# A change to a kernel

A Trainium2 kernel in Tile. Each change is traced through the code before it is run; then its result is given, and at the end why.

## The inputs

From the reference program:

~~~python
D_MODEL = 1024
BATCH = 1
SEQ = 512
DEPTH = 2
HEAD_DIM = 64
HG_HEADS = 4
HG_WIDTH = HG_HEADS * HEAD_DIM
HG_CHUNK = 64
ATT_HEADS = 8
ATT_KV_HEADS = 2
ATT_WIDTH = ATT_HEADS * HEAD_DIM
ATT_KV_WIDTH = ATT_KV_HEADS * HEAD_DIM
WINDOW = 128
ROPE_THETA = 10000.0
SG_GROUPS = 4
SG_WIDTH = SG_GROUPS * HEAD_DIM
SG_CHUNK = 128
MIX_WIDTH = HG_WIDTH + ATT_WIDTH + SG_WIDTH
IN_SPLITS = (HG_WIDTH, HG_WIDTH, HG_WIDTH, HG_WIDTH,
             ATT_WIDTH, ATT_KV_WIDTH, ATT_KV_WIDTH,
             SG_WIDTH, SG_WIDTH)
IN_WIDTH = sum(IN_SPLITS)
D_FF = 2816
PLE_DIM = 256
N_NORMS = 8
EPS = 1e-6
MASK_VALUE = -1e30
LB_FLOOR = 1e-30
kernel_name = "hybrid_hgrn2_swa_sink_sgu_macaron"
_drawn_inputs = setup_inputs
def setup_inputs(seed: int = 0) -> dict:
    key = jax.random.key(seed)
    ks = jax.random.split(key, 20)
    def nrm(k, shape, scale):
        return jax.random.normal(k, shape, jnp.float32) * scale
    x = nrm(ks[0], (BATCH, SEQ, D_MODEL), 1.0)
    p = nrm(ks[1], (DEPTH, BATCH, SEQ, PLE_DIM), 1.0)
    positions = (jnp.arange(SEQ, dtype=jnp.int32)[None, :]
                 + jax.random.randint(ks[2], (BATCH, 1), 0, 1024, dtype=jnp.int32))
    return {
        "x": x,
        "p": p,
        "positions": positions,
        "norm_gains": 1.0 + nrm(ks[3], (DEPTH, N_NORMS, D_MODEL), 0.05),
        "w_in": nrm(ks[4], (DEPTH, D_MODEL, IN_WIDTH), D_MODEL ** -0.5),
        "w_out": nrm(ks[5], (DEPTH, MIX_WIDTH, D_MODEL), MIX_WIDTH ** -0.5),
        "ffn1_gate_up": nrm(ks[6], (DEPTH, D_MODEL, 2 * D_FF), D_MODEL ** -0.5),
        "ffn1_down": nrm(ks[7], (DEPTH, D_FF, D_MODEL), D_FF ** -0.5),
        "ffn2_gate_up": nrm(ks[8], (DEPTH, D_MODEL, 2 * D_FF), D_MODEL ** -0.5),
        "ffn2_down": nrm(ks[9], (DEPTH, D_FF, D_MODEL), D_FF ** -0.5),
        "hgrn_lb_logits": nrm(ks[10], (DEPTH, HG_WIDTH), 0.5),
        "hgrn_norm_gain": 1.0 + nrm(ks[11], (DEPTH, HEAD_DIM), 0.05),
        "attn_sinks": nrm(ks[12], (DEPTH, ATT_HEADS), 0.5),
        "sg_ln_gain": 1.0 + nrm(ks[13], (DEPTH, SG_WIDTH), 0.05),
        "sg_spatial_w": nrm(ks[14], (DEPTH, SG_GROUPS, SG_CHUNK, SG_CHUNK), SG_CHUNK ** -0.5),
        "sg_spatial_b": 1.0 + nrm(ks[15], (DEPTH, SG_GROUPS, SG_CHUNK), 0.1),
        "ple_proj": nrm(ks[16], (DEPTH, PLE_DIM, D_MODEL), PLE_DIM ** -0.5),
        "ple_gate": nrm(ks[17], (DEPTH, D_MODEL, D_MODEL), D_MODEL ** -0.5),
    }
def setup_inputs(seed=0):
    import zlib
    import numpy as np
    out = dict(_drawn_inputs(seed))
    spreads = {}
    factors = {'attn_sinks': 7.766, 'sg_ln_gain': 3.297, 'hgrn_norm_gain': 3.585}
    for name, (base, spread) in spreads.items():
        noise = np.random.default_rng([zlib.crc32(name.encode()), seed]).standard_normal(out[name].shape)
        drawn = base * np.exp(spread * noise) if base else spread * noise
        out[name] = __import__('jax').numpy.asarray(drawn.astype(out[name].dtype))
    for name, factor in factors.items():
        out[name] = (out[name] * factor).astype(out[name].dtype)
    return out
~~~

## The kernel

This version passes the check below.

~~~python
import math
from contextlib import ExitStack
import numpy as np
import concourse.bass as bass
import concourse.tile as tile
from concourse import mybir
from concourse._compat import with_exitstack
F32 = mybir.dt.float32
F32R = mybir.dt.float32r
I32 = mybir.dt.int32
U8 = mybir.dt.uint8
BF16 = mybir.dt.bfloat16
AF = mybir.ActivationFunctionType
ALU = mybir.AluOpType
AX = mybir.AxisListType
PSUM = bass.MemoryType.PSUM
P = 128
D = 1024
S = 512
NT = S // P
KD = D // P
DFF = 2816
KF = DFF // P
EPS = 1e-6
NLEV = 7
TINY = 1e-30
CUT = 2.0 ** -60
ALL = slice(None)
def shape_constants():
    c = {}
    c["c_ident"] = np.eye(P, dtype=np.float32)
    rot = np.zeros((P, P), np.float32)
    for b in range(0, P, 64):
        for d in range(32):
            rot[b + d + 32, b + d] = -1.0
            rot[b + d, b + d + 32] = 1.0
    c["c_rot"] = rot
    inv = (np.float64(10000.0) ** (-(np.arange(32, dtype=np.float32)) / np.float32(32)).astype(np.float64)).astype(np.float32)
    c["c_inv"] = np.tile(inv, 4).reshape(P, 1)
    spans = np.zeros((P, 8, P), np.float32)
    lmask = np.zeros((P, NLEV, 64), np.float32)
    tt = np.arange(P)
    for lv in range(NLEV):
        s = 64 >> lv
        for t in range(P):
            mid = t // (2 * s) * 2 * s + s
            if t >= mid:
                spans[mid:t + 1, lv, t] = 1.0
            else:
                spans[t + 1:mid, lv, t] = 1.0
        second = tt[(tt // s) % 2 == 1]
        for i, t in enumerate(second):
            base = t // (2 * s) * 2 * s
            lmask[base:base + s, lv, i] = 1
    spans[:, 7, :] = (tt[:, None] <= tt[None, :])
    c["c_spans"] = spans.reshape(P, 8 * P)
    c["c_lmask"] = lmask.reshape(P, NLEV * 64)
    band = np.full((P, 2 * P), -1e30, np.float32)
    for q in range(P):
        band[q, q + 1:q + P + 1] = 0.0
    c["c_band"] = band
    c["c_triu"] = np.triu(np.ones((P, P), np.float32))
    hm = np.zeros((P, 2), np.float32)
    hm[:64, 0] = 1.0
    hm[64:, 1] = 1.0
    c["c_hm"] = hm
    return c
@with_exitstack
def kernel_body(ctx: ExitStack, tc: tile.TileContext, a: dict, out: bass.AP, phases=None):
    nc = tc.nc
    seq = phases or [(l, f) for l in range(2) for f in ("ffn1", "mix", "ffn2", "ple")]
    const = ctx.enter_context(tc.tile_pool(name="const", bufs=1))
    hpool = ctx.enter_context(tc.tile_pool(name="hpool", bufs=1))
    hT_pool = ctx.enter_context(tc.tile_pool(name="hT", bufs=4))
    wpool = ctx.enter_context(tc.tile_pool(name="w", bufs=5))
    small = ctx.enter_context(tc.tile_pool(name="small", bufs=8))
    psum = ctx.enter_context(tc.tile_pool(name="psum", bufs=2, space=PSUM))
    bpool = ctx.enter_context(tc.tile_pool(name="boundary", bufs=1))
    upool = ctx.enter_context(tc.tile_pool(name="tiles", bufs=1))
    U_BUFS = {"l": 25, "o": 4, "t": 9, "r": 5}
    def ctile(name, shape, dt=F32, bufs=1):
        return const.tile(shape, dt, tag=name, name=name, bufs=bufs)
    PS_BUFS = {"pg": 2, "pm": 4, "pt": 2}
    def ps(name, tag):
        return psum.tile([P, 512], F32, tag=tag, name=name, bufs=PS_BUFS[tag])
    def ut(name, tag, dt=F32):
        return upool.tile([P, 512], dt, tag=tag, name=name, bufs=U_BUFS[tag])
    def bt(name):
        return ut(name, "r")
    def sm(name, w=1, tag="n"):
        return small.tile([P, 8], F32, tag="sm" + tag, name=name)[:, :w]
    def load_const(name, src, shape=None, dt=F32):
        t = ctile(name, shape or list(src.shape), dt)
        nc.sync.dma_start(t[:], src)
        return t
    ident = load_const("ident", a["c_ident"])
    h = []
    for t in range(NT):
        ht = hpool.tile([P, D], F32, tag=f"h{t}", name=f"h{t}")
        nc.sync.dma_start(ht[:], a["x"][0, t * P:(t + 1) * P, :])
        h.append(ht)
    mhalf = ctile("mhalf", [P, 8])
    nc.vector.memset(mhalf[:], -0.5)
    WST = 2
    lo_turn = [0]
    LOMOD = 1000
    def split_lo(out_, in_, hi):
        lo_turn[0] += 1
        eng = nc.gpsimd if lo_turn[0] % LOMOD == 1 else nc.vector
        eng.tensor_tensor(out=out_, in0=in_, in1=hi.bitcast(F32), op=ALU.subtract)
    def load_w(view, k=None, utag=None):
        st = wpool.tile([P, 1024], F32, tag="wst", name="wst", bufs=WST)
        nc.sync.dma_start(st[:].rearrange("p (a b) -> p a b", a=k) if k else st[:], view)
        if utag:
            his = [ut("uwh", utag, F32R) for _ in range(2)]
            los = [ut("uwl", utag, F32R) for _ in range(2)]
            for n in range(2):
                nc.scalar.copy(his[n][:], st[:, n * 512:(n + 1) * 512])
                split_lo(los[n][:], st[:, n * 512:(n + 1) * 512], his[n][:])
            return lambda c, w=512: (his[c // 512][:, c % 512:c % 512 + w], los[c // 512][:, c % 512:c % 512 + w])
        hi = wpool.tile([P, 1024], F32R, tag="whi", name="whi")
        lo = wpool.tile([P, 1024], F32R, tag="wlo", name="wlo")
        nc.scalar.copy(hi[:], st[:])
        split_lo(lo[:], st[:], hi[:])
        return lambda c, w=512: (hi[:, c:c + w], lo[:, c:c + w])
    def pow_mhalf(v, w=1, tag="n"):
        r = sm("r", w, tag)
        nc.gpsimd.tensor_tensor(out=r, in0=v, in1=mhalf[:, :w], op=ALU.pow)
        return r
    HN = [slice(0, 512), slice(512, 1024)]
    def load_gain(l, i):
        g = []
        for n in range(2):
            g.append(bpool.tile([P, 512], F32, tag="gain", name=f"gain{l}{i}{n}", bufs=4))
            nc.sync.dma_start(g[n][:], a["norm_gains"][l, i:i + 1, HN[n]].to_broadcast([P, 512]))
        return g
    def post_tile(t, parts, g, scale):
        sums = sm("ssq", 2)
        tmp = [bt("tmp") for _ in range(2)]
        v = sm("v")
        for n in range(2):
            nc.scalar.activation(tmp[n][:], parts[n], AF.Square, accum_out=sums[:, n:n + 1])
            if n:
                nc.vector.tensor_scalar(out=v, in0=sums[:, 0:1], scalar1=sums[:, 1:2], scalar2=D * EPS, op0=ALU.add, op1=ALU.add)
            nc.vector.scalar_tensor_tensor(out=tmp[n][:], in0=parts[n], scalar=scale, in1=g[n][:],
                                           op0=ALU.mult, op1=ALU.mult)
        r = pow_mhalf(v)
        for n in range(2):
            nc.vector.scalar_tensor_tensor(out=h[t][:, HN[n]], in0=tmp[n][:], scalar=r, in1=h[t][:, HN[n]],
                                     op0=ALU.mult, op1=ALU.add)
    def new_hT(name):
        his = [hT_pool.tile([P, 4, S], F32R, tag="hT", name=f"{name}h{i}") for i in range(2)]
        los = [hT_pool.tile([P, 4, S], F32R, tag="hT", name=f"{name}l{i}") for i in range(2)]
        return his, los
    def pre_tile(t, g, hT):
        his, los = hT
        ss = sm("ss", 2)
        hn = [bt("hn") for _ in range(2)]
        for n in range(2):
            nc.scalar.activation(hn[n][:], h[t][:, HN[n]], AF.Square, accum_out=ss[:, n:n + 1])
        v = sm("v")
        nc.vector.tensor_scalar(out=v, in0=ss[:, 0:1], scalar1=ss[:, 1:2], scalar2=D * EPS, op0=ALU.add, op1=ALU.add)
        r = pow_mhalf(v)
        for n in range(2):
            nc.vector.scalar_tensor_tensor(out=hn[n][:], in0=h[t][:, HN[n]], scalar=r, in1=g[n][:], op0=ALU.mult, op1=ALU.mult)
        for q in range(2):
            pt = ps("ptr", "pt")
            for j in range(4):
                nc.tensor.transpose(pt[:, j * P:(j + 1) * P], hn[q][:, j * P:(j + 1) * P], ident[:])
            p3 = pt[:].rearrange("p (j s) -> p j s", j=4)
            hi = his[q][:, :, t * P:(t + 1) * P]
            nc.scalar.copy(hi, p3)
            nc.vector.tensor_tensor(out=los[q][:, :, t * P:(t + 1) * P], in0=p3, in1=hi.bitcast(F32), op=ALU.subtract)
    def split_ps(pt, name, tag):
        hi, lo = ut(name + "h", tag, F32R), ut(name + "l", tag, F32R)
        nc.scalar.copy(hi[:], pt)
        nc.vector.tensor_tensor(out=lo[:], in0=pt, in1=hi[:].bitcast(F32), op=ALU.subtract)
        return hi, lo
    def mm3(acc, lhs, rhs, first, last):
        (lh, ll), (rh, rl) = lhs, rhs
        nc.tensor.matmul(acc, lh, rh, start=first, stop=False)
        nc.tensor.matmul(acc, lh, rl, start=False, stop=False)
        nc.tensor.matmul(acc, ll, rh, start=False, stop=last)
    def cut(pair, sl):
        return pair[0][:, sl], pair[1][:, sl]
    def hT_k(hT, k, tok):
        return hT[0][k // 4][:, k % 4, tok], hT[1][k // 4][:, k % 4, tok]
    def tsl(t):
        return slice(t * P, (t + 1) * P)
    TAIL = 3
    chains = []
    HALVES = [slice(0, 256), slice(256, 512)]
    def ffn(l, w_gu, w_down, i, ends, hook):
        def load_gu(mp):
            w = {}
            for q in range(2):
                for gu in range(2):
                    c0 = gu * DFF + mp * 256
                    w[gu, q] = load_w(w_gu[q * 512:(q + 1) * 512, c0:c0 + 256].rearrange("(k p) c -> p k c", p=P), 4)
            return w
        w = load_gu(0)
        yield
        hT = hTs[i]
        gT = [None] * KF
        for mp in range(KF // 2):
            parts = HALVES if mp == 0 else [slice(0, 512)]
            tags = [("pg", "pm"), ("pm", "pt")][mp % 2]
            acc = {(m, gu): ps(f"gu{m}{gu}", tags[m]) for m in range(2) for gu in range(2)}
            for tok in parts:
                for m in range(2):
                    for gu in range(2):
                        for k in range(KD):
                            mm3(acc[m, gu][:, tok], w[gu, k // 4]((k % 4) * 256 + m * P, P),
                                hT_k(hT, k, tok), k == 0, k == KD - 1)
                    if tok.stop == 512:
                        gT[mp * 2 + m] = ut("g", "l")
                        sg = ut("sg", "r")
                        nc.scalar.activation(sg[:], acc[m, 0][:], AF.Silu)
                        nc.vector.tensor_tensor(out=gT[mp * 2 + m][:], in0=acc[m, 1][:], in1=sg[:], op=ALU.mult)
            if mp + 1 < KF // 2:
                w = load_gu(mp + 1)
        hook()
        gpost, npre = ends()
        ORD = {0: "pt", 1: "pg", 2: "pm", 3: "pm"}
        accs = {(t, n): ps(f"acc{t}{n}", ORD[t]) for t in range(NT) for n in range(2)}
        ws, gs = {}, {}
        for k in range(KF):
            ws[k] = load_w(w_down[k * P:(k + 1) * P, :])
            gh, gl = ut("gh", "t", F32R), ut("gl", "t", F32R)
            nc.scalar.copy(gh[:], gT[k][:])
            nc.vector.tensor_tensor(out=gl[:], in0=gT[k][:], in1=gh[:].bitcast(F32), op=ALU.subtract)
            gs[k] = gh, gl
            if k < KF - TAIL:
                for t in range(NT):
                    for n in range(2):
                        mm3(accs[t, n][:], cut(gs[k], tsl(t)), ws[k](n * 512), k == 0, False)
        for t in range(NT):
            tail = [(n, k) for n in range(2) for k in range(KF - TAIL, KF)]
            for n, k in (sorted(tail, key=lambda x: x[1]) if t == NT - 1 else tail):
                mm3(accs[t, n][:], cut(gs[k], tsl(t)), ws[k](n * 512), False, k == KF - 1)
        for t in range(NT):
            chains.append((t, [accs[t, n][:] for n in range(2)], gpost, 16.0, npre))
    def ple(l, i, ends):
        wp = [load_w(a["ple_proj"][l, k * P:(k + 1) * P, :], utag="l") for k in range(2)]
        raw = [ut("praw", "r") for _ in range(2)]
        for j in range(2):
            nc.sync.dma_start(raw[j][:].rearrange("p (t c) -> p t c", t=2),
                              a["p"][l, 0, j * 256:(j + 1) * 256, :].rearrange("(t p) c -> p t c", p=P))
        pT = []
        for k in range(2):
            pt = ps("ppT", "pm")
            for t in range(NT):
                nc.tensor.transpose(pt[:, tsl(t)], raw[t // 2][:, (t % 2) * 256 + k * P:(t % 2) * 256 + (k + 1) * P], ident[:])
            pT.append(split_ps(pt[:], "pT", "t"))
        wg = [load_w(a["ple_gate"][l, k * P:(k + 1) * P, :], utag="l" if k < 3 else None) for k in range(KD)]
        yield
        hT = hTs[i]
        gpost, npre = ends()
        for t in range(NT):
            pj = [ps("pj", "pm") for n in range(2)]
            gt = [ps("gate", "pg") for n in range(2)]
            for n in range(2):
                for k in range(2):
                    mm3(pj[n][:], cut(pT[k], tsl(t)), wp[k](n * 512), k == 0, k == 1)
            ks = list(range(KD)) if t < NT - 1 else [3, 4, 5, 6, 7, 0, 1, 2]
            steps = [(n, k) for n in range(2) for k in ks]
            if t == NT - 1:
                steps = [(n, k) for k in ks[:5] for n in range(2)] + [(n, k) for n in range(2) for k in ks[5:]]
            for n, k in steps:
                mm3(gt[n][:], hT_k(hT, k, tsl(t)), wg[k](n * 512), k == ks[0], k == ks[-1])
            ys = []
            for n in range(2):
                y = ut("y", "t")
                nc.scalar.activation(y[:], gt[n][:], AF.Sigmoid)
                nc.vector.tensor_tensor(out=y[:], in0=pj[n][:], in1=y[:], op=ALU.mult)
                ys.append(y[:])
            if t < NT - 1:
                post_tile(t, ys, gpost, 32.0)
                npre(t)
        chains.append((NT - 1, ys, gpost, 32.0, npre))
    mixers = any(f == "mix" for _, f in seq)
    C = {}
    def mix_setup():
        for n in ("rot", "hm", "band", "inv"):
            C[n] = load_const(n, a["c_" + n])
        C["lmask"] = ctile("lmask", [P, NLEV * 64], U8)
        lm = ut("lmst", "r")
        nc.sync.dma_start(lm[:, :NLEV * 64], a["c_lmask"])
        nc.vector.tensor_copy(C["lmask"][:], lm[:, :NLEV * 64])
        C["spans"] = ctile("spans", [P, 8 * P], F32R)
        for i in range(2):
            st = ut("spst", "r")
            nc.sync.dma_start(st[:], a["c_spans"][:, i * 512:(i + 1) * 512])
            nc.vector.tensor_copy(C["spans"][:, i * 512:(i + 1) * 512], st[:])
        lb = ctile("lb", [P, 8, 4])
        lg = ctile("lg", [P, 4])
        nc.sync.dma_start(lg[:].rearrange("p (l c) -> p l c", l=2), a["hgrn_lb_logits"].rearrange("l (c p) -> p l c", p=P))
        mx, e, sm_, pr = ctile("lbm", [P, 2]), ctile("lbe", [P, 4]), ctile("lbs", [P, 2]), ctile("lbp", [P, 4])
        nc.vector.tensor_tensor(out=mx[:], in0=lg[:, 0:2], in1=lg[:, 2:4], op=ALU.max)
        for l in range(2):
            nc.vector.tensor_tensor(out=e[:, 2 * l:2 * l + 2], in0=lg[:, 2 * l:2 * l + 2], in1=mx[:], op=ALU.subtract)
        pl = nc.scalar.preload_act_table_set("natural_log_exp_and_others")
        with tc.issue_after(tc.keep_in_program_order(pl).ins):
            nc.scalar.activation(e[:], e[:], AF.Exp)
            nc.vector.tensor_tensor(out=sm_[:], in0=e[:, 0:2], in1=e[:, 2:4], op=ALU.add)
            nc.vector.reciprocal(sm_[:], sm_[:])
            for l in range(2):
                nc.vector.tensor_tensor(out=pr[:, 2 * l:2 * l + 2], in0=e[:, 2 * l:2 * l + 2], in1=sm_[:], op=ALU.mult)
            LB, A_, CC, CA, KD_, OM, T0, T1 = (lb[:, i, :] for i in range(8))
            nc.vector.tensor_tensor(out=LB[:, 0:2], in0=pr[:, 0:2], in1=pr[:, 0:2], op=ALU.subtract)
            nc.vector.tensor_tensor(out=LB[:, 2:4], in0=pr[:, 0:2], in1=pr[:, 2:4], op=ALU.add)
            nc.vector.tensor_tensor(out=LB[:, 2:4], in0=LB[:, 2:4], in1=pr[:, 0:2], op=ALU.subtract)
            nc.vector.tensor_scalar(out=T0, in0=LB, scalar1=TINY, scalar2=None, op0=ALU.max)
            nc.vector.tensor_tensor(out=KD_, in0=T0, in1=LB, op=ALU.subtract)
            nc.vector.tensor_scalar(out=T1, in0=T0, scalar1=1.0 / CUT, scalar2=1.0, op0=ALU.mult, op1=ALU.min)
            nc.vector.tensor_scalar(out=T0, in0=T0, scalar1=CUT, scalar2=None, op0=ALU.max)
            nc.scalar.activation(T0, T0, AF.Ln)
            nc.scalar.activation(T1, T1, AF.Ln)
            nc.vector.tensor_tensor(out=A_, in0=T0, in1=T1, op=ALU.add)
            nc.vector.tensor_scalar(out=OM, in0=LB, scalar1=-1.0, scalar2=1.0, op0=ALU.mult, op1=ALU.add)
            nc.vector.tensor_scalar(out=CC, in0=OM, scalar1=CUT, scalar2=None, op0=ALU.max)
            nc.scalar.activation(CC, CC, AF.Ln)
            nc.vector.tensor_tensor(out=CA, in0=CC, in1=A_, op=ALU.subtract)
        C["lb"] = dict(A=A_, c=CC, cA=CA, kd=KD_, om=OM)
        pi = ut("pi", "r", I32)
        nc.sync.dma_start(pi[:], a["positions"].to_broadcast([P, S]))
        ang = ut("ang", "r")
        nc.vector.tensor_copy(ang[:], pi[:])
        nc.vector.tensor_scalar(out=ang[:], in0=ang[:], scalar1=C["inv"][:, 0:1], scalar2=None, op0=ALU.mult)
        C1 = 6.28125
        r1 = 2 * math.pi - C1
        C2 = math.floor(r1 * 2 ** 18) / 2 ** 18
        r2 = r1 - C2
        C3 = math.floor(r2 * 2 ** 28) / 2 ** 28
        C4 = float(np.float32(r2 - C3))
        MAGIC = 1.5 * 2 ** 23
        for nm, turn, off in (("sin", 0.0, 0.0), ("cos", 0.25, math.pi / 2)):
            tb = ctile(nm, [P, S])
            n_ = ut("nturn", "r")
            nc.vector.tensor_scalar(out=n_[:], in0=ang[:], scalar1=float(np.float32(1 / (2 * math.pi))), scalar2=turn, op0=ALU.mult, op1=ALU.add)
            nc.vector.tensor_scalar(out=n_[:], in0=n_[:], scalar1=MAGIC, scalar2=None, op0=ALU.add)
            nc.vector.tensor_scalar(out=n_[:], in0=n_[:], scalar1=MAGIC, scalar2=None, op0=ALU.subtract)
            src = ang
            for cst in (C1, C2, C3, C4):
                nc.vector.scalar_tensor_tensor(out=tb[:], in0=n_[:], scalar=-cst, in1=src[:], op0=ALU.mult, op1=ALU.add)
                src = tb
            if off:
                nc.vector.tensor_scalar(out=tb[:], in0=tb[:], scalar1=float(np.float32(off)), scalar2=None, op0=ALU.add)
            nc.vector.tensor_scalar(out=tb[:], in0=tb[:], scalar1=3.1415925, scalar2=-3.1415925, op0=ALU.min, op1=ALU.max)
            C[nm] = tb
        for nm in ("sin", "cos"):
            nc.scalar.activation(C[nm][:], C[nm][:], AF.Sin)
        C["S"] = [[ctile(f"S{c}{i}", [P, P]) for i in range(2)] for c in range(2)]
        for c in range(2):
            for i in range(2):
                nc.gpsimd.memset(C["S"][c][i][:], 0.0)
    def mix_params(l):
        d = {}
        d["sink"] = ctile("sink", [P, 8], bufs=2)
        nc.sync.dma_start(d["sink"][:], a["attn_sinks"][l:l + 1, :].to_broadcast([P, 8]))
        d["hgain"] = ctile("hgain", [P, 64], bufs=2)
        nc.sync.dma_start(d["hgain"][:], a["hgrn_norm_gain"][l:l + 1, :].to_broadcast([P, 64]))
        d["lng"] = ctile("lng", [P, 256])
        nc.sync.dma_start(d["lng"][:], a["sg_ln_gain"][l:l + 1, :].to_broadcast([P, 256]))
        d["sgb"] = ctile("sgb", [P, 4], bufs=2)
        nc.sync.dma_start(d["sgb"][:], a["sg_spatial_b"][l].rearrange("g t -> t g"))
        raw = ut("sgw", "r")
        nc.sync.dma_start(raw[:].rearrange("p (g s) -> p g s", g=4), a["sg_spatial_w"][l].rearrange("g t s -> t g s"))
        triu = ut("triu", "r")
        nc.sync.dma_start(triu[:, :P], a["c_triu"])
        pt = ps("wT", "pt")
        for g in range(4):
            nc.tensor.transpose(pt[:, tsl(g)], raw[:, tsl(g)], ident[:])
        d["wT"] = ctile("wT", [P, 512])
        nc.vector.tensor_tensor(out=d["wT"][:].rearrange("p (g s) -> p g s", g=4), in0=pt[:].rearrange("p (g s) -> p g s", g=4),
                                in1=triu[:, :P].unsqueeze(1).to_broadcast([P, 4, P]), op=ALU.mult)
        return d
    def mix(l, i, ends, prms):
        yield from mix_body(l, i, ends, prms)
    def mix_body(l, i_, ends, prms):
        W = a["w_in"][l]
        tt, stt, ts_ = nc.vector.tensor_tensor, nc.vector.scalar_tensor_tensor, nc.vector.tensor_scalar
        act = nc.scalar.activation
        def rows_cols(c0, in_l=0):
            return [load_w(W[j * 256:(j + 1) * 256, c0:c0 + 512].rearrange("(k p) c -> p k c", p=P), 2,
                           "l" if j < in_l else None) for j in range(4)]
        def cols(c0):
            return [load_w(W[q * 512:(q + 1) * 512, c0:c0 + 256].rearrange("(k p) c -> p k c", p=P), 4) for q in range(2)]
        def tok_gemm(w, t, name):
            acc = ps(name, "pg")
            for k in range(KD):
                mm3(acc[:], hT_k(hT, k, tsl(t)), w[k // 2]((k % 2) * 512), k == 0, k == KD - 1)
            return acc
        def chan_gemm(w, m, name):
            acc = ps(name, "pg")
            for k in range(KD):
                mm3(acc[:], w[k // 4]((k % 4) * 256 + m * P, P), hT_k(hT, k, ALL), k == 0, k == KD - 1)
            return acc
        w = rows_cols(1792, 2)
        yield
        hT = hTs[i_]
        prm = prms[i_]
        ug = []
        for t in range(NT):
            acc = tok_gemm(w, t, "sg")
            u = ut("ug", "l")
            act(u[:], acc[:], AF.Gelu_apprx_tanh)
            st6, mv = sm("bn6", 6, "s"), sm("mv", 3, "s")
            nc.vector.bn_stats(st6, u[:, 256:])
            nc.vector.bn_aggr(mv[:, 0:2], st6)
            ts_(out=mv[:, 2:3], in0=mv[:, 1:2], scalar1=EPS, scalar2=None, op0=ALU.add)
            r = pow_mhalf(mv[:, 2:3], tag="s")
            ts_(out=u[:, 256:], in0=u[:, 256:], scalar1=mv[:, 0:1], scalar2=r, op0=ALU.subtract, op1=ALU.mult)
            nc.gpsimd.tensor_tensor(out=u[:, 256:], in0=u[:, 256:], in1=prm["lng"][:], op=ALU.mult)
            ug.append(u)
        pl = tc.keep_in_program_order(nc.scalar.preload_act_table_set("natural_log_exp_and_others"))
        def lact(*args, **kw):
            with tc.issue_after(pl.ins):
                act(*args, **kw)
        lbp = {k_: v_[:, 2 * l:2 * l + 2] for k_, v_ in C["lb"].items()}
        w = cols(256)
        kk, lfT = [], []
        for c in range(2):
            z = chan_gemm(w, c, "zf")
            sc = {k_: v_[:, c:c + 1] for k_, v_ in lbp.items()}
            L, ls, kx, M = ut("L", "t"), ut("ls", "t"), ut("kx", "l"), ut("M", "t")
            lact(L[:], z[:], AF.Abs)
            lact(L[:], L[:], AF.Exp, scale=-1.0)
            lact(L[:], L[:], AF.Ln, bias=1.0)
            stt(out=ls[:], in0=z[:], scalar=0.0, in1=L[:], op0=ALU.min, op1=ALU.subtract)
            stt(out=kx[:], in0=z[:], scalar=0.0, in1=L[:], op0=ALU.max, op1=ALU.add)
            lact(kx[:], kx[:], AF.Exp, scale=-1.0)
            ts_(out=kx[:], in0=kx[:], scalar1=sc["om"], scalar2=sc["kd"], op0=ALU.mult, op1=ALU.subtract)
            kk.append(kx)
            lact(L[:], ls[:], AF.Abs, bias=sc["cA"])
            lact(L[:], L[:], AF.Exp, scale=-1.0)
            lact(L[:], L[:], AF.Ln, bias=1.0)
            ts_(out=M[:], in0=ls[:], scalar1=sc["c"], scalar2=sc["A"], op0=ALU.add, op1=ALU.max)
            nc.vector.tensor_tensor(out=M[:], in0=M[:], in1=L[:], op=ALU.add)
            pt = ps("lfT", "pt")
            for n in range(NT):
                nc.tensor.transpose(pt[:, tsl(n)], M[:, tsl(n)], ident[:])
            lfT.append(split_ps(pt[:], "lfT", "l"))
        w = cols(0)
        qp = []
        dg = []
        for c in range(2):
            z = chan_gemm(w, c, "zq")
            pads = [ut("qp", "l") for _ in range(2)]
            for i in range(2):
                for g in range(2):
                    act(pads[i][:, g * 256:(g + 1) * 256], z[:, i * 256:(i + 1) * 256], AF.Copy, scale=C["hm"][:, g:g + 1])
            qp.append(pads)
            prod = ut("qk", "t")
            tt(out=prod[:], in0=z[:], in1=kk[c][:], op=ALU.mult)
            psd = ps("dg", "pt")
            for n in range(NT):
                nc.tensor.matmul(psd[:, n * 2:n * 2 + 2], prod[:, tsl(n)], C["hm"][:], start=True, stop=True)
            d_ = sm("dgc", 8, "d")
            nc.vector.tensor_copy(d_, psd[:, 0:8])
            dg.append(d_)
        w = rows_cols(512)
        vt, gt = [ut("vt", "l") for _ in range(2)], [ut("gt", "l") for _ in range(2)]
        for t in range(NT):
            acc = tok_gemm(w, t, "ig")
            half = slice((t % 2) * 256, (t % 2) * 256 + 256)
            nc.scalar.copy(vt[t // 2][:, half], acc[:, :256])
            nc.scalar.copy(gt[t // 2][:, half], acc[:, 256:])
        for i in range(2):
            g, e = gt[i], ut("ge", "t")
            lact(e[:], g[:], AF.Abs)
            lact(e[:], e[:], AF.Exp, scale=-1.0)
            lact(e[:], e[:], AF.Ln, bias=1.0)
            stt(out=e[:], in0=g[:], scalar=0.0, in1=e[:], op0=ALU.min, op1=ALU.subtract)
            lact(e[:], e[:], AF.Exp)
            nc.gpsimd.tensor_tensor(out=g[:].rearrange("p (a d) -> p a d", d=64), in0=e[:].rearrange("p (a d) -> p a d", d=64),
                                    in1=prm["hgain"][:].unsqueeze(1).to_broadcast([P, 8, 64]), op=ALU.mult)
        def vtok(n):
            return vt[n // 2][:, (n % 2) * 256:(n % 2) * 256 + 256]
        oT = [dict() for _ in range(NT)]
        def sgu(n):
            pm = ps("sgm", "pt")
            for g in range(4):
                nc.tensor.matmul(pm[:, g * 64:(g + 1) * 64], prm["wT"][:, tsl(g)], ug[n][:, 256 + g * 64:256 + (g + 1) * 64], start=True, stop=True)
            for g in range(4):
                gs = slice(g * 64, (g + 1) * 64)
                stt(out=ug[n][:, gs], in0=pm[:, gs], scalar=prm["sgb"][:, g:g + 1], in1=ug[n][:, gs], op0=ALU.add, op1=ALU.mult)
        def sg_out(i):
            pt = ps("sgT", "pt")
            for j in range(4):
                nc.tensor.transpose(pt[:, tsl(j)], ug[2 * i + j // 2][:, tsl(j % 2)], ident[:])
            o = split_ps(pt[:], "osg", "l")
            for j in range(4):
                oT[2 * i + j // 2][6 + j % 2] = cut(o, tsl(j))
        ogs = {}
        KENG = [nc.gpsimd, nc.gpsimd]
        def hgrn(n):
            po = ps("ho", "pm")
            aT = ut("aT", "t")
            for c in range(2):
                E = []
                mis = ut("mis", "t")
                qb, sfx, ks, kT = (mis[:, tsl(j)] for j in range(4))
                for i in range(2):
                    pe = ps("pe", "pm")
                    sp = C["spans"][:, i * 512:(i + 1) * 512]
                    nc.tensor.matmul(pe[:], lfT[c][0][:, tsl(n)], sp, start=True, stop=False)
                    nc.tensor.matmul(pe[:], lfT[c][1][:, tsl(n)], sp, start=False, stop=True)
                    e = ut("E", "t")
                    lact(e[:], pe[:], AF.Exp)
                    E.append(e)
                    if i == 1 and n < NT - 1:
                        tot = sm("tot", 1, "h")
                        nc.vector.tensor_copy(tot, pe[:, 511:512])
                        lact(sfx, pe[:, 384:], AF.Exp, scale=-1.0, bias=tot)
                for g in range(2):
                    hp, q0 = slice(g * 64, (g + 1) * 64), g * 256 + (n % 2) * P
                    tt(out=qb[hp, :], in0=qp[c][n // 2][hp, q0:q0 + P], in1=E[1][hp, 384:], op=ALU.mult)
                if n < NT - 1:
                    nc.gpsimd.tensor_tensor(out=ks, in0=kk[c][:, tsl(n)], in1=sfx, op=ALU.mult)
                at = aT[:, c * 256:(c + 1) * 256].rearrange("p (g i) -> p g i", g=2)
                tt(out=at, in0=ident[:].unsqueeze(1).to_broadcast([P, 2, P]),
                   in1=dg[c][:, 2 * n:2 * n + 2].unsqueeze(2).to_broadcast([P, 2, P]), op=ALU.mult)
                for i in range(2):
                    nl = 4 if i == 0 else 3
                    K = ut("Kl", "t")
                    KENG[i].tensor_tensor(out=K[:, :nl * P].rearrange("p (l t) -> p l t", l=nl), in0=E[i][:, :nl * P].rearrange("p (l t) -> p l t", l=nl),
                                            in1=kk[c][:, tsl(n)].unsqueeze(1).to_broadcast([P, nl, P]), op=ALU.mult)
                    Q = ut("Ql", "t")
                    pa = ps("pa", "pm")
                    for j in range(nl):
                        lv = i * 4 + j
                        s = 64 >> lv
                        qv = qp[c][n // 2][:].rearrange("p (g t) -> p g t", g=2)[:, :, (n % 2) * P:(n % 2 + 1) * P]
                        qv = qv.rearrange("p g (b h s) -> p g b h s", h=2, s=s)[:, :, :, 1, :]
                        ev = E[i][:, tsl(j)].rearrange("p (b h s) -> p b h s", h=2, s=s)[:, :, 1, :]
                        nb = 64 // s
                        tt(out=Q[:, tsl(j)].rearrange("p (g b s) -> p g b s", g=2, s=s), in0=qv,
                           in1=ev.unsqueeze(1).to_broadcast([P, 2, nb, s]), op=ALU.mult)
                        nc.tensor.matmul(pa[:, tsl(j)], K[:, tsl(j)], Q[:, tsl(j)], start=True, stop=True)
                    for j in range(nl):
                        lv = i * 4 + j
                        s = 64 >> lv
                        nb = 64 // s
                        dst = at.rearrange("p g (b h s) -> p g b h s", h=2, s=s)[:, :, :, 1, :]
                        mk = C["lmask"][:, lv * 64:(lv + 1) * 64].rearrange("p (b s) -> p b s", s=s).unsqueeze(1).to_broadcast([P, 2, nb, s])
                        nc.vector.copy_predicated(dst, mk, pa[:, tsl(j)].rearrange("p (g b s) -> p g b s", g=2, s=s))
                cs = slice(c * P, (c + 1) * P)
                if n:
                    nc.tensor.matmul(po[:, cs], qb, C["S"][c][n % 2][:], start=True, stop=False)
                for g in range(2):
                    hs = slice(c * P + g * 64, c * P + g * 64 + 64)
                    nc.tensor.matmul(po[:, hs], at[:, g, :], vtok(n)[:, hs], start=not n, stop=g == 1 or not n)
                if n < NT - 1:
                    pk = ps("pk", "pm")
                    nc.tensor.transpose(pk[:, :P], ks, ident[:])
                    nc.scalar.copy(kT, pk[:, :P])
                    nc.tensor.matmul(pk[:, P:256], kT, vtok(n)[:, cs], start=True, stop=True)
                    Sn = C["S"][c][(n + 1) % 2]
                    for g in range(2):
                        hp = slice(g * 64, (g + 1) * 64)
                        if n == 0:
                            nc.vector.tensor_copy(Sn[hp, hp], pk[hp, P + g * 64:P + g * 64 + 64])
                        else:
                            stt(out=Sn[hp, hp], in0=C["S"][c][n % 2][hp, hp], scalar=E[1][hp, 511:512],
                                in1=pk[hp, P + g * 64:P + g * 64 + 64], op0=ALU.mult, op1=ALU.add)
            if n % 2 == 0:
                ogs[n // 2] = ut("og", "t")
            og = ogs[n // 2][:, (n % 2) * 256:(n % 2) * 256 + 256]
            act(og, po[:, :256], AF.Square)
            s4 = sm("s4", 4, "h")
            nc.vector.tensor_reduce(out=s4, in_=og.rearrange("p (a d) -> p a d", d=64), axis=AX.X, op=ALU.add)
            ts_(out=s4, in0=s4, scalar1=1.0 / 64, scalar2=EPS, op0=ALU.mult, op1=ALU.add)
            r = pow_mhalf(s4, 4, "h")
            tt(out=og.rearrange("p (a d) -> p a d", d=64), in0=po[:, :256].rearrange("p (a d) -> p a d", d=64),
               in1=r.unsqueeze(2).to_broadcast([P, 4, 64]), op=ALU.mult)
            nc.vector.tensor_tensor(out=og, in0=og, in1=gt[n // 2][:, (n % 2) * 256:(n % 2) * 256 + 256], op=ALU.mult)
        def hg_out(i):
            pt = ps("hgT", "pt")
            for j in range(4):
                nc.tensor.transpose(pt[:, tsl(j)], ogs[i][:, tsl(j)], ident[:])
            o = split_ps(pt[:], "ohg", "o")
            for j in range(4):
                oT[2 * i + j // 2][j % 2] = cut(o, tsl(j))
        for n in range(NT):
            sgu(n)
            if n % 2:
                sg_out(n // 2)
        for n in range(NT):
            hgrn(n)
            if n % 2:
                hg_out(n // 2)
        def rope(acc, outs):
            raw, t1 = ut("raw", "r"), ut("t1", "r")
            nc.scalar.copy(raw[:], acc[:])
            pr = ps("rot", "pg")
            nc.tensor.matmul(pr[:], C["rot"][:], raw[:], start=True, stop=True)
            nc.gpsimd.tensor_tensor(out=t1[:], in0=raw[:], in1=C["cos"][:], op=ALU.mult)
            tt(out=raw[:], in0=pr[:], in1=C["sin"][:], op=ALU.mult)
            for rows, dst in outs:
                tt(out=dst[rows, :], in0=raw[rows, :], in1=t1[rows, :], op=ALU.add)
        w = cols(1536)
        R0, R1 = slice(0, 64), slice(64, 128)
        kd = [ut("kd", "l") for _ in range(2)]
        rope(chan_gemm(w, 0, "zk"), [(R0, kd[0]), (R1, kd[1])])
        nc.scalar.copy(kd[0][R1, :], kd[0][R0, :])
        nc.scalar.copy(kd[1][R0, :], kd[1][R1, :])
        av = ut("avT", "r")
        nc.scalar.copy(av[:], chan_gemm(w, 1, "zv")[:])
        pt = ps("avp", "pg")
        for n in range(NT):
            nc.tensor.transpose(pt[:, tsl(n)], av[:, tsl(n)], ident[:])
        va = ut("va", "l")
        nc.scalar.copy(va[:], pt[:])
        qr = []
        for i in range(2):
            w = cols(1024 + i * 256)
            for m in range(2):
                q = ut("qr", "l")
                rope(chan_gemm(w, m, "zaq"), [(ALL, q)])
                qr.append(q)
        def attention(n):
            nk = 2 if n else 1
            k0 = max(n - 1, 0) * P
            Pm = {}
            mx, nm, den, sk = (sm(x, 8, "a") for x in ("mx", "nm", "den", "sk"))
            for g in range(2):
                for p_ in range(2):
                    pr = slice(p_ * 64, p_ * 64 + 64)
                    sc = ps("sc", "pm")
                    pm = ut("Pm", "t")
                    Pm[g, p_] = pm
                    for jj in range(2):
                        nc.tensor.matmul(sc[:, jj * 256:jj * 256 + nk * P], qr[2 * g + jj][pr, tsl(n)], kd[g][pr, k0:k0 + nk * P], start=True, stop=True)
                    for jj in range(2):
                        hd = 4 * g + 2 * jj + p_
                        nc.vector.tensor_tensor_reduce(out=pm[:, jj * 256:jj * 256 + nk * P], in0=sc[:, jj * 256:jj * 256 + nk * P],
                                                       in1=C["band"][:, 256 - nk * P:], scale=0.125, scalar=prm["sink"][:, hd:hd + 1],
                                                       op0=ALU.add, op1=ALU.max, accum_out=mx[:, hd:hd + 1])
                        ts_(out=nm[:, hd:hd + 1], in0=mx[:, hd:hd + 1], scalar1=-1.0, scalar2=None, op0=ALU.mult)
                        lact(pm[:, jj * 256:jj * 256 + nk * P], pm[:, jj * 256:jj * 256 + nk * P], AF.Exp, bias=nm[:, hd:hd + 1], accum_out=den[:, hd:hd + 1])
            tt(out=sk, in0=prm["sink"][:], in1=mx, op=ALU.subtract)
            lact(sk, sk, AF.Exp)
            tt(out=den, in0=den, in1=sk, op=ALU.add)
            nc.vector.reciprocal(den, den)
            po = ps("ao", "pm")
            for g in range(2):
                PT = []
                for p_ in range(2):
                    for jj in range(2):
                        hd = 4 * g + 2 * jj + p_
                        nc.vector.tensor_scalar(out=Pm[g, p_][:, jj * 256:jj * 256 + nk * P], in0=Pm[g, p_][:, jj * 256:jj * 256 + nk * P],
                                                scalar1=den[:, hd:hd + 1], scalar2=None, op0=ALU.mult)
                for kb in range(nk):
                    pt = ps("pT", "pm")
                    for p_ in range(2):
                        for jj in range(2):
                            nc.tensor.transpose(pt[:, tsl(2 * p_ + jj)], Pm[g, p_][:, jj * 256 + kb * P:jj * 256 + (kb + 1) * P], ident[:])
                    pts = ut("PT", "t")
                    if kb:
                        nc.vector.tensor_copy(pts[:], pt[:])
                    else:
                        nc.scalar.copy(pts[:], pt[:])
                    PT.append(pts)
                for kb in range(nk):
                    for p_ in range(2):
                        nc.tensor.matmul(po[p_ * 64:(p_ + 1) * 64, g * 256:(g + 1) * 256], va[:, k0 + kb * P + g * 64:k0 + kb * P + (g + 1) * 64],
                                         PT[kb][:, p_ * 256:(p_ + 1) * 256], start=kb == 0, stop=kb == nk - 1)
            ats = split_ps(po[:], "oat", "t")
            for j in range(4):
                oT[n][2 + j] = cut(ats, tsl(j))
        attention(0)
        gpost, npre = ends()
        ks = [6, 7, 3, 4, 5, 0, 1, 2]
        wo = {k: load_w(a["w_out"][l, k * P:(k + 1) * P, :], utag="l" if k < 3 else None) for k in ks}
        def out_gemm(t):
            acc = [ps("wo", "pg") for n in range(2)]
            steps = [(n, k) for n in range(2) for k in ks]
            if t == NT - 1:
                steps = [(n, k) for k in ks[:5] for n in range(2)] + [(n, k) for n in range(2) for k in ks[5:]]
            for n, k in steps:
                mm3(acc[n][:], oT[t][k], wo[k](n * 512), k == ks[0], k == ks[-1])
            return [x[:] for x in acc]
        for n in range(1, NT):
            attention(n)
            post_tile(n - 1, out_gemm(n - 1), gpost, 32.0)
            npre(n - 1)
        chains.append((NT - 1, out_gemm(NT - 1), gpost, 32.0, npre))
    PRE = {"ffn1": 0, "mix": 2, "ffn2": 4, "ple": 6}
    hTs = {}
    def make_pre(i):
        if i >= len(seq):
            def fin(t):
                nc.sync.dma_start(out[0, t * P:(t + 1) * P, :], h[t][:])
            return fin
        l, f = seq[i]
        g = load_gain(l, PRE[f])
        for n in range(2):
            nc.gpsimd.tensor_scalar(out=g[n][:], in0=g[n][:], scalar1=32.0, scalar2=None, op0=ALU.mult)
        hTs[i] = new_hT(f"hT{i}")
        return lambda t: pre_tile(t, g, hTs[i])
    def maker(i):
        def ends():
            l, f = seq[i]
            return load_gain(l, PRE[f] + 1), make_pre(i + 1)
        return ends
    prms = {}
    state = {"setup": not mixers}
    def hook_for(i):
        def hook():
            if i + 1 < len(seq) and seq[i + 1][1] == "mix":
                if not state["setup"]:
                    mix_setup()
                    state["setup"] = True
                prms[i + 1] = mix_params(seq[i + 1][0])
        return hook
    def phase(i):
        l, f = seq[i]
        if f == "mix":
            return mix(l, i, maker(i), prms)
        if f == "ple":
            return ple(l, i, maker(i))
        return ffn(l, a[f + "_gate_up"][l], a[f + "_down"][l], i, maker(i), hook_for(i))
    def drain(gen):
        for _ in gen:
            pass
    if seq[0][1] == "mix":
        hook_for(-1)()
    pre = make_pre(0)
    run = phase(0)
    next(run)
    for t in range(NT):
        pre(t)
    for i in range(len(seq)):
        drain(run)
        todo = list(chains)
        chains.clear()
        if i + 1 < len(seq):
            run = phase(i + 1)
            next(run)
        for t, parts, g, scale, npre in todo:
            post_tile(t, parts, g, scale)
            npre(t)
_INS = ["x", "p", "positions", "norm_gains", "w_in", "w_out", "ffn1_gate_up", "ffn1_down", "ffn2_gate_up", "ffn2_down",
        "hgrn_lb_logits", "hgrn_norm_gain", "attn_sinks", "sg_ln_gain", "sg_spatial_w", "sg_spatial_b", "ple_proj", "ple_gate"]
def kernel(**inputs):
    import concourse.bacc as _bacc
    from concourse.bass_utils import run_bass_kernel_spmd as _run
    nc = _bacc.Bacc("TRN2", target_bir_lowering=False, num_devices=1)
    arrays, aps = {}, {}
    named = {n: np.ascontiguousarray(inputs[n]) for n in _INS}
    named.update(shape_constants())
    for name, arr in named.items():
        arrays[f"in_{name}_dram"] = arr
        aps[name] = nc.dram_tensor(f"in_{name}_dram", arr.shape, mybir.dt.from_np(arr.dtype), kind="ExternalInput").ap()
    o = nc.dram_tensor("out_0_dram", (1, S, D), F32, kind="ExternalOutput").ap()
    with tile.TileContext(nc) as tc:
        kernel_body(tc, aps, o)
    r = _run(nc, [arrays], core_ids=[0])
    return r.results[0]["out_0_dram"]
~~~

## The check

Each version is built for the chip and then run in the instruction-level simulator with its race detector on. The run must end, and the outputs must be finite and agree with the reference within bounds. A version can fail by a data race, a semaphore race, a deadlock, NaN or inf, wrong values, a read of memory that it has not written, or a refusal by the build. The simulator fills memory that was never written with NaN and refuses most reads of bytes that still belong to an earlier tile. Tile gives a tile its slot at its first write; tiles of one tag take their slots in the order in which the code first writes them, while other ready work may be reordered; a deadlock over slots is found when the kernel is built.

## Change 1, to the kernel above

~~~diff
--- before.py
+++ after.py
@@ -72,7 +72,7 @@
     const = ctx.enter_context(tc.tile_pool(name="const", bufs=1))
     hpool = ctx.enter_context(tc.tile_pool(name="hpool", bufs=1))
     hT_pool = ctx.enter_context(tc.tile_pool(name="hT", bufs=4))
-    wpool = ctx.enter_context(tc.tile_pool(name="w", bufs=5))
+    wpool = ctx.enter_context(tc.tile_pool(name="w", bufs=4))
     small = ctx.enter_context(tc.tile_pool(name="small", bufs=8))
     psum = ctx.enter_context(tc.tile_pool(name="psum", bufs=2, space=PSUM))
     bpool = ctx.enter_context(tc.tile_pool(name="boundary", bufs=1))
~~~

### Trace

1. The diff has one hunk. `wpool = ... bufs=5` becomes `bufs=4`. It sets the slot count of every tag in pool "w" that gives no count of its own. `wst` is asked for with `bufs=WST`, which is 2, so it is unchanged. `whi` and `wlo`, both [P, 1024] of 4 bytes, go from 5 slots to 4 each. No PSUM tag, shape, index or semaphore is edited.

2. Space: two tags lose one slot of 4096 bytes per partition, so 8 KiB less is used. Nothing grows, and no space refusal can come from this.

3. Who takes slots: `load_w` without `utag` takes one `whi` and one `wlo`. With `utag="l"` it takes two `uwh` and two `uwl` from `upool` tag "l" instead. The question for each phase is how many untagged weights must be resident before the first of them can be released.

4. FFN gate/up: `load_gu` makes 2 x 2 = 4 untagged loads. At mp=0, four slots are filled, and the matmuls for m, gu and k read all four. `load_gu(1)` is written after those matmuls, so its first `nc.scalar.copy(hi[:], st[:])` waits on matmuls that need only the four resident tiles. The same holds at mp=5 and at mp=10, where no further load follows. Four suffice, with less prefetch.

5. FFN down: for k=0..18, each `ws[k]` is read in its own trip by the 8 `mm3` calls, then freed. k=19, 20 and 21 stay until the tail loop, which makes 3 resident. The tail matmuls need only those three. The next phase's `next(run)` writes its loads after them; a fourth load fits and a fifth waits on the tail, which depends on nothing newer. That closes.

6. Mix, input projections: `rows_cols(1792, 2)` puts j=0,1 in tag "l" and j=2,3 in pool "w", so 2 slots. `cols(256)`, `cols(0)`, `cols(1536)` and each `cols(1024 + i * 256)` take 2. `rows_cols(512)` takes 4, read in each of the 4 trips of `tok_gemm`. Four resident at once fits exactly, and earlier pairs are released by matmuls written earlier.

7. Mix, output projection: `ks = [6, 7, 3, 4, 5, 0, 1, 2]` and `utag="l" if k < 3 else None`. The untagged loads, in first-write order, are k = 6, 7, 3, 4, 5, five of them. Slots 0..3 take 6, 7, 3 and 4 once the last `cols` weights are done. Load 5 needs one of these four released. Can any be released early? Each `out_gemm(t)` for t=0..3 reads every k, so the last reader of `wo[6]` is in `out_gemm(3)`, and the same is true of 7, 3 and 4.

8. Can `out_gemm(3)` run before `wo[5]` is written? It reads `wo[5]` itself, but only its matmuls on 6, 7, 3 and 4 would have to finish to free a slot. Its `acc` is two `ps("wo", "pg")` tiles, and "pg" has 2 slots. `out_gemm(0)` takes both slots at its first matmuls, on k=6. They free only after `post_tile(0, ...)` reads them, and it needs the finished sums, which include `wo[5](n * 512)`. Tiles of one tag are first written in code order, so the accumulators of t=1, 2 and 3 cannot overtake those of t=0. Reordering of ready work does not help.

9. The cycle is therefore: the copy into `whi` for k=5 waits for the release of `wo[6]`; that release waits for `out_gemm(3)`; that waits for the "pg" slots of t=0; those wait for the t=0 matmul on k=5; and that waits for the copy. With the old count of 5, all of 6, 7, 3, 4 and 5 fit and no such edge existed.

10. PLE: `wg` for k=0..7 uses `utag="l" if k < 3 else None`, so k=3..7 are again five untagged loads. Each is read for every t, and `gt` sits in two "pg" slots per t. `wg[7]` waits for `wg[3]`, whose last reader is at t=3, while t=0 needs `wg[7]` first. It is the same cycle a second time, reached later in the sequence.

11. Races or stale reads: every tile keeps its writer and readers, and slot reuse still carries a wait, so no unordered access or foreign bytes arise. Values would not change if the kernel could run.

12. Weighing: the FFN phases fit in four slots. The mixer's output projection needs five weights resident and has four, on every schedule, and PLE repeats the fault. The slot cycle is expected to be found when the kernel is built, ahead of any simulated result. The forecast is a deadlock.

Verdict before the run: it deadlocks (chance of passing: 2 in 100).

### Result

The version deadlocked.

~~~text
DeadlockException: Deadlock detected!
Tile gain050_6434 (needed by I-6435, InstDMACopy from kernel.py::135) is waiting for a slot of tag 'gain' of pool 'boundary' (bufs=4); all of that tag's slots are held by gain030_4169, gain031_4171, gain040_4173, gain041_4175.
Tile whi_4209 (needed by I-4211, InstTensorCopy from kernel.py::123) is waiting for a slot of tag 'whi' (without tag= or offset=, a tile's tag is its name) of pool 'w' (bufs=4); all of that tag's slots are held by whi_4185, whi_4191, whi_4197, whi_4203.
Tile wo_4525 (needed by I-4527, InstMatmult from kernel.py::181) is waiting for a slot of tag 'pg' of pool 'psum' (bufs=2); all of that tag's slots are held by wo_4340, wo_4341.
Tile wst_4854 (needed by I-4855, InstDMACopy from kernel.py::113) is waiting for a slot of tag 'wst' (without tag= or offset=, a tile's tag is its name) of pool 'w' (bufs=2); all of that tag's slots are held by wst_4207, wst_4848.
Tile Pm_4648 (needed by I-4651, InstCustomDveAnt from kernel.py::637) is waiting for a slot of tag 't' of pool 'tiles' (bufs=9); all of that tag's slots are held by Pm_4618, Pm_4628, Pm_4638, oath_4165, oath_4336, oath_4521, oatl_4166, oatl_4337, oatl_4522.
If the tiles on a line above must be live at the same time, raise bufs= for their tag or give some of them another tag.
  line 757, in kernel: with tile.TileContext(nc) as tc:
~~~

## Trying a fix

Steps 7 to 10 found this: `whi_4209` is k=5, the four holders are k=6, 7, 3, 4, and `wo_4525` waits on "pg". Moving k=3 to tag "l" in both phases leaves four untagged; the mixer then needs 27 "l" slots, PLE 24, so "l" grows to 27.

~~~diff
--- before.py
+++ after.py
@@ -78,5 +78,5 @@
     bpool = ctx.enter_context(tc.tile_pool(name="boundary", bufs=1))
     upool = ctx.enter_context(tc.tile_pool(name="tiles", bufs=1))
-    U_BUFS = {"l": 25, "o": 4, "t": 9, "r": 5}
+    U_BUFS = {"l": 27, "o": 4, "t": 9, "r": 5}
     def ctile(name, shape, dt=F32, bufs=1):
         return const.tile(shape, dt, tag=name, name=name, bufs=bufs)
@@ -253,5 +253,5 @@
                 nc.tensor.transpose(pt[:, tsl(t)], raw[t // 2][:, (t % 2) * 256 + k * P:(t % 2) * 256 + (k + 1) * P], ident[:])
             pT.append(split_ps(pt[:], "pT", "t"))
-        wg = [load_w(a["ple_gate"][l, k * P:(k + 1) * P, :], utag="l" if k < 3 else None) for k in range(KD)]
+        wg = [load_w(a["ple_gate"][l, k * P:(k + 1) * P, :], utag="l" if k < 4 else None) for k in range(KD)]
         yield
         hT = hTs[i]
@@ -673,5 +673,5 @@
         gpost, npre = ends()
         ks = [6, 7, 3, 4, 5, 0, 1, 2]
-        wo = {k: load_w(a["w_out"][l, k * P:(k + 1) * P, :], utag="l" if k < 3 else None) for k in ks}
+        wo = {k: load_w(a["w_out"][l, k * P:(k + 1) * P, :], utag="l" if k < 4 else None) for k in ks}
         def out_gemm(t):
             acc = [ps("wo", "pg") for n in range(2)]
~~~

Four untagged weights now fit the four slots in both phases. In the mixer, tag "l" holds osg 4, kd 2, va 1, qr 4 and sixteen weight tiles, exactly 27. PLE needs 8 + 16 = 24. Two more slots add 4 KiB per partition against 8 KiB saved, so space is safe. The risk is one miscounted "l" tile, since the mixer has no spare slot; the count makes a pass likely. Chance of passing: 92 in 100.

The patched version passed the check.

The run confirms that four `whi` and `wlo` slots suffice in all phases once both lists leave four untagged weights; the patched version was not run on a chip. The patch cures the fault. It gives up half of the saving: two more "l" slots add 4 KiB per partition against the 8 KiB saved. The forecast's claim that the mixer needs 27 "l" slots is too strong: 27 is the number of tiles if none is released early. The last reads of `kd[0]`, `qr[0]` and `qr[1]` are the g=0 scores of `attention(3)`, which do not wait for `out_gemm(0)`; the message shows three `Pm` tiles of that call already holding slots, and the first two are the g=0 tiles. The mixer may therefore do with fewer. No run tested the PLE hunk alone, or whether 26 "l" slots would do.

## Why change 1 failed

The rule is that tiles of one tag are first written in code order, joined to the slot counts in the code: a tile whose readers span all token trips keeps its slot through the last trip, so such tiles may not outnumber the slots when the first trip needs them all and the accumulators' slots keep the last trip from starting before the first has ended. Before the change, `bufs=5` gave the five untagged weights of each list a slot each.

On a chip. The build stops while the instructions are being ordered, so no program exists and nothing reaches a chip.

The trace in hindsight. The forecast was right, by the real cause; steps 7 to 9 decided it. Recounted: `KF - TAIL` is 19, so k=0..18 in step 5 holds, and two tags times 4096 bytes is 8 KiB. The failing build stopped in the layer 0 mixer, so it left step 10 open: PLE's second cycle was never shown by a run. The patched version removes it by `k < 4`, without a test of that hunk alone. Its pass also bears out steps 4 to 6, that four slots serve the FFN phases and the mixer's input projections.

To carry over. When a pool's default `bufs` is lowered, count for each phase the tiles of every tag without its own count that stay live across the whole token loop. Then check whether the first trip's accumulators, in full PSUM tags, need the tile that cannot get a slot.
